# A change to a kernel

A Trainium2 kernel in Tile for eight cores. Each change is traced through the code before it is run; then its result is given, and at the end why.

## The inputs

From the reference program:

~~~python
D_MODEL = 1024
BATCH = 1
SEQ = 2048
DEPTH = 1
MLA_HEADS = 4
MLA_NOPE = 128
MLA_ROPE = 64
MLA_V = 128
Q_LORA = D_MODEL // 4
KV_LORA = D_MODEL // 8
MLA_QK = MLA_NOPE + MLA_ROPE
MLA_WIDTH = MLA_HEADS * MLA_V
DIFF_HEADS = 4
DIFF_D = 64
DIFF_V = 2 * DIFF_D
DIFF_QK_WIDTH = DIFF_HEADS * 2 * DIFF_D
DIFF_WIDTH = DIFF_HEADS * DIFF_V
MIX_WIDTH = MLA_WIDTH + DIFF_WIDTH
IN_WIDTH = Q_LORA + KV_LORA + MLA_ROPE + 2 * DIFF_QK_WIDTH + DIFF_WIDTH
SPLITS = (Q_LORA, Q_LORA + KV_LORA, Q_LORA + KV_LORA + MLA_ROPE,
          Q_LORA + KV_LORA + MLA_ROPE + DIFF_QK_WIDTH,
          Q_LORA + KV_LORA + MLA_ROPE + 2 * DIFF_QK_WIDTH)
D_FF = 4 * D_MODEL
N_BUCKETS = 32
MAX_DISTANCE = 128
ROPE_THETA = 10000.0
EPS = 1e-6
Q_BLOCK = 128
kernel_name = "hybrid_mla_diffattn_encoder_layer"
_drawn_inputs = setup_float32
def setup_float32(seed: int = 0) -> dict:
    key = jax.random.key(0)
    ks = jax.random.split(key, 24)
    f32 = jnp.float32
    def w(k, shape, fan_in):
        return jax.random.normal(k, shape, f32) * fan_in ** -0.5
    def gain(k, shape):
        return 1.0 + 0.02 * jax.random.normal(k, shape, f32)
    L = DEPTH
    return {
        "x": jax.random.normal(ks[0], (BATCH, SEQ, D_MODEL), f32),
        "attn_norm_w": gain(ks[1], (L, D_MODEL)),
        "w_in": w(ks[2], (L, D_MODEL, IN_WIDTH), D_MODEL),
        "q_a_norm_w": gain(ks[3], (L, Q_LORA)),
        "w_uq": w(ks[4], (L, Q_LORA, MLA_HEADS * MLA_QK), Q_LORA),
        "kv_a_norm_w": gain(ks[5], (L, KV_LORA)),
        "w_ukv": w(ks[6], (L, KV_LORA, MLA_HEADS * (MLA_NOPE + MLA_V)), KV_LORA),
        "mla_q_norm_w": gain(ks[7], (L, MLA_QK)),
        "mla_k_norm_w": gain(ks[8], (L, MLA_QK)),
        "diff_q_norm_w": gain(ks[9], (L, DIFF_D)),
        "diff_k_norm_w": gain(ks[10], (L, DIFF_D)),
        "lambda_q1": 0.1 * jax.random.normal(ks[11], (L, DIFF_D), f32),
        "lambda_k1": 0.1 * jax.random.normal(ks[12], (L, DIFF_D), f32),
        "lambda_q2": 0.1 * jax.random.normal(ks[13], (L, DIFF_D), f32),
        "lambda_k2": 0.1 * jax.random.normal(ks[14], (L, DIFF_D), f32),
        "diff_out_norm_w": gain(ks[15], (L, DIFF_V)),
        "w_out": w(ks[16], (L, MIX_WIDTH, D_MODEL), MIX_WIDTH),
        "mlp_norm_w": gain(ks[17], (L, D_MODEL)),
        "w_up": w(ks[18], (L, D_MODEL, D_FF), D_MODEL),
        "w_down": w(ks[19], (L, D_FF, D_MODEL), D_FF),
        "rel_bias": 0.5 * jax.random.normal(ks[20], (N_BUCKETS, DIFF_HEADS), f32),
    }
def setup_float32(seed=0):
    import zlib
    import numpy as np
    out = dict(_drawn_inputs(seed))
    spreads = {}
    factors = {'q_a_norm_w': 8.0,
     'kv_a_norm_w': 8.0,
     'mla_q_norm_w': 8.0,
     'mla_k_norm_w': 8.0,
     'diff_q_norm_w': 4.787,
     'diff_k_norm_w': 4.698,
     'lambda_k2': 2.838,
     'diff_out_norm_w': 27.606,
     'mlp_norm_w': 9.249}
    for name, (base, spread) in spreads.items():
        noise = np.random.default_rng([zlib.crc32(name.encode()), seed]).standard_normal(out[name].shape)
        drawn = base * np.exp(spread * noise) if base else spread * noise
        out[name] = __import__('jax').numpy.asarray(drawn.astype(out[name].dtype))
    for name, factor in factors.items():
        out[name] = (out[name] * factor).astype(out[name].dtype)
    return out
def setup_inputs():
    return {k: jnp.asarray(v).astype(jnp.bfloat16) for k, v in setup_float32(0).items()}
~~~

## The kernel

This version passes the check below. Parts that the changes do not touch are left out, as marked.

~~~python
import math
import ml_dtypes
import numpy as np
import concourse.bass as bass
from concourse import mybir
BF = mybir.dt.bfloat16
HF = mybir.dt.float16
F32 = mybir.dt.float32
AF = mybir.ActivationFunctionType
ALU = mybir.AluOpType
AX = mybir.AxisListType
EPS = 1e-6
ALL = [list(range(8))]
LAM_INIT = 0.2
# ... lines 15 to 20 stand in the diff
def input_shard_spec():
    return {"rel_bias": (None, ("core_a", "core_b"))}
def _bucket(rel):
# ... lines 24 to 35 left out
    cs = np.zeros((8, 128, 2, 2, 32), np.float32)
    mask = np.zeros((8, 64, 1024), np.float32)
    sel = np.zeros((8, 128, 2), np.float32)
# ... lines 39 to 62 left out
    oh = np.zeros((32, 512), np.float32)
    oh[_bucket(rel), np.arange(512)] = 1.0
# ... lines 65 to 73 left out
def kernel(tc, ins, outs):
    nc = tc.nc
    cs_np, mask_np, sel_np, one_np, oh_np, id_np, idh_np = _tables()
    cs_d = nc.inline_tensor(cs_np, name="c_cs")
    mask_d = nc.inline_tensor(mask_np, name="c_mask")
    sel_d = nc.inline_tensor(sel_np, name="c_sel")
    one_d = nc.inline_tensor(one_np, name="c_one")
    oh_d = nc.inline_tensor(oh_np, name="c_oh")
    idh_d = nc.inline_tensor(idh_np, name="c_idh")
    id_d = nc.inline_tensor(id_np, name="c_id")
    nc.scalar.preload_act_table_set("natural_log_exp_and_others")
    pid = nc.sync.partition_id()
    x = ins["x"][0]
    out = outs[0][0]
    def bc(ap, shape, axis):
        return ap.unsqueeze(axis).to_broadcast(shape)
    rcm = tc.sbuf_pool(name="rcv", bufs=1, side="right")
    rcv = rcm.__enter__()
    with tc.sbuf_pool(name="pers", bufs=1) as pers, tc.tile_pool(
        name="dr", bufs=1, space=bass.MemoryType.DRAM
    ) as dr:
        ident = pers.tile([128, 128], BF, name="ident")
        identh = pers.tile([128, 128], HF, name="identh")
        eps = pers.tile([128, 1], F32, name="eps")
        nln64 = pers.tile([128, 1], F32, name="nln64")
        gT = pers.tile([128, 32], F32, name="gT")
        wq = pers.tile([128, 4], F32, name="wq")
# ... lines 101 to 103 left out
        recvA = rcv.tile([128, 8, WA], HF, name="recvA")
        recvB = rcv.tile([128, 8, WB], HF, name="recvB")
        KD = [rcv.tile([128, 2, 2, 8, 64], HF, name=f"KD{m}") for m in range(2)]
        QD = [rcv.tile([128, 2, 8, 64], HF, name=f"QD{m}") for m in range(2)]
        QM = rcv.tile([128, 2, 8, 64], HF, name="QM")
        QRZ = [rcv.tile([128, 2, 8, 64], HF, name=f"QRZ{o}") for o in range(2)]
        mixT = [pers.tile([128, 2, 8, 64], HF, name=f"mixT{b}") for b in range(2)]
# ... lines 111 to 183 stand in the diff
            sA = sendA[:].rearrange("p (g h) f -> p g h f", h=2)
            sB = sendB[:].rearrange("p (g h) f -> p g h f", h=2)
            def gtile(name="gp"):
                return ps1.tile([128, 512], F32, name=name, tag="g", bufs=5)
            def ttile(name="tp"):
                return ps1.tile([128, 1024], HF, name=name, tag="t", bufs=3)
            def gains(lo, hi):
                tp = ps1.tile([128, 1024], BF, name="gtp", tag="t", bufs=3)
# ... lines 192 to 198 stand in the diff
                nc.scalar.activation(out=junk[:], in_=xt[t][:], func=AF.Square, scale=1.0 / 32, accum_out=rt[:, 0:1])
                nc.scalar.activation(out=rt[:, 0:1], in_=rt[:, 0:1], func=AF.Ln, bias=eps[:])
                nc.scalar.activation(out=rt[:, 1:2], in_=rt[:, 0:1], func=AF.Exp, scale=-0.5)
                xn = p1.tile([128, 1024], HF, name=f"xn{t}")
                nc.vector.tensor_scalar(out=xn[:], in0=xt[t][:], scalar1=rt[:, 1:2], scalar2=None, op0=ALU.mult)
                tp = ttile()
# ... lines 205 to 217 left out
            def proj(t, lo, w):
                ps = gtile()
                for k in range(8):
                    nc.tensor.matmul(
                        ps[:, :w], xT[:, k, t * 128:(t + 1) * 128], win[:, k, lo:lo + w], start=(k == 0), stop=(k == 7)
                    )
                return ps
            def dnorm(t, lo):
                ps = proj(t, lo, 512)
                sq = pw.tile([128, 512], F32, name="sq")
# ... lines 228 to 261 left out
            for t in range(2):
                ps = proj(t, 1472, 512)
                for h in range(2):
                    o = t if h == 0 else 1 - t
                    dst = sA[:, :, h, DV + o * 128:DV + o * 128 + 128]
                    src = ps[:].rearrange("p (g f) -> p g f", g=4)
                    if h == 0:
# ... lines 269 to 408 stand in the diff
            nc.vector.scalar_tensor_tensor(out=lrf[:, 3:4], in0=lrf[:, 2:3], scalar=sel[:, 0:1], in1=lrf[:, 1:2], op0=ALU.mult, op1=ALU.add)
            for m, pr in ((0, slice(64, 72)), (1, slice(0, 64))):
                nc.vector.tensor_scalar(out=KD[m][pr, 0].rearrange("p a b c -> p (a b c)"), in0=kmask[pr, :], scalar1=lrf[pr, 2:3], scalar2=8.0, op0=ALU.mult, op1=ALU.mult)
            tb = p1.tile([32, 128], BF, name="tb")
            nc.vector.tensor_copy(out=tb[:], in_=tab[:].to_broadcast([32, 128]))
            ps = gtile()
# ... lines 415 to 424 left out
            lp = p1.tile([128, 2, 64], F32, name="lp")
            nc.vector.tensor_tensor(out=lp[:], in0=lv[:, 0:4:2, :], in1=lv[:, 1:4:2, :], op=ALU.mult)
            l2 = p1.tile([128, 2], F32, name="l2")
# ... lines 428 to 448 stand in the diff
                return psa.tile([128, 1024], dt, name="tp2", tag="t", bufs=1)
            def emit_S(u, o):
                kind, t, m = u["kind"], u["t"], u["m"]
                j, blk = t % 4, t // 4
# ... lines 453 to 495 left out
            def emit_exp(u, o):
                nc.scalar.activation(
                    out=u["P"][:, o].transpose([0, 2, 1, 3]),
                    in_=u["S"][o][:].rearrange("p b (r i) -> p b r i", r=8),
                    func=AF.Exp,
                    scale=u["sc"],
# ... lines 502 to 509 stand in the diff
                    return
                n = 2 if kind == 1 else 1
                nc.vector.tensor_tensor(out=st[:, 0:n, 2], in0=st[:, 0:n, 0], in1=st[:, 0:n, 1], op=ALU.add)
                nc.vector.reciprocal(st[:, 0:n, 3], st[:, 0:n, 2])
                P = u["P"]
                rl2 = None
                if kind == 1:
# ... lines 517 to 522 left out
                    nc.vector.tensor_scalar(
                        out=rl2, in0=st[:, 0, 3:4], scalar1=st[:, 0, 3:4], scalar2=1.0 / 128, op0=ALU.mult, op1=ALU.mult
                    )
# ... lines 526 to 533 stand in the diff
                rv, off = (recvB, VV) if kind == 0 else (recvA, DV)
                if o == 0:
                    d["O"] = psa.tile([128, 512], F32, name="O", tag="O", bufs=1)
                O = d["O"][:, 0:128]
# ... lines 538 to 554 left out
            def emit_tail():
# ... lines 556 to 564 left out
                src = tp.rearrange("p (r i) -> p r i", r=2)
                if kind == 0:
                    nc.vector.tensor_copy(out=dst, in_=src)
                else:
                    nc.vector.tensor_scalar(out=dst, in0=src, scalar1=wq[:, 3:4], scalar2=None, op0=ALU.mult)
            def filler(eng):
# ... lines 571 to 578 stand in the diff
                    PT = ap_.tile([128, 8, 128], BF, name="PT", bufs=3)
                    flat = PT[:].rearrange("p a b -> p (a b)")
                    if eng == "v":
# ... lines 582 to 587 left out
            def exchange(blk):
                with tc.collective(replica_groups=ALL, shared_outs=[recv2[blk][:]], sems=1, stream=f"x{blk}") as cc:
                    (sm,) = cc.sems
                    cc.remote_dma_broadcast_einops(recv2[blk][:], send2[blk][:], remote_sem=sm, rearrange="R p S k f -> S p R k f")
                    cc.wait_inc(sm, 16, acquire=[recv2[blk][:]])
# ... lines 593 to 599 stand in the diff
                    for c in range(8):
                        kind, gg = c // 4, c % 4
# ... lines 602 to 610 left out
                return h2
            def h2tr(blk, h2):
# ... lines 613 to 619 stand in the diff
            MLA = lambda t: ("m", t)
            order = [DIFF(0), DIFF(1), DIFF(2), DIFF(3), MLA(0), DIFF(4), MLA(1), DIFF(5), MLA(2), DIFF(6), MLA(3), DIFF(7), MLA(4), MLA(5), MLA(6), MLA(7)]
            units = []
            for kd, t in order:
                if kd == "d":
                    st = None
                    for m in range(2):
                        units.append({"kind": 1, "t": t, "m": m, "sc": 0.125})
# ... lines 628 to 644 stand in the diff
                            u["P0"] = units[k - 1]["P"]
                        u["st"] = cur
# ... lines 647 to 655 left out
                    if u is not None:
                        emit_nm(u)
# ... lines 658 to 669 stand in the diff
            acm.__exit__(None, None, None)
            rcm.__exit__(None, None, None)
            with tc.sbuf_pool(name="mlpB", bufs=1, side="right") as mb:
# ... lines 673 to 688 left out
                def down(blk):
                    for n in range(2):
# ... lines 691 to 697 left out
                        with tc.collective(replica_groups=ALL, shared_outs=[ro[:]], sems=1, stream=f"o{blk}{n}") as cc:
                            (sm,) = cc.sems
                            cc.remote_dma_broadcast_einops(ro[:], osb[:], remote_sem=sm, repeat="R p f -> S p R f")
                            cc.wait_inc(sm, 16, acquire=[ro[:]])
# ... lines 702 to 704 left out
                with tc.manual_schedule(engines={ET.PE}):
                    up(0)
                    h2p = outproj(1)
                    h2tr(1, h2p)
# ... lines 709 to 711 stand in the diff
~~~

## The check

Each version is built for the chip and then run in the instruction-level simulator with its race detector on. The run must end, and the outputs must be finite and agree with the reference within bounds. A version can fail by a data race, a semaphore race, a deadlock, NaN or inf, wrong values, a read of memory that it has not written, or a refusal by the build. The simulator fills memory that was never written with NaN and refuses most reads of bytes that still belong to an earlier tile. Tile gives a tile its slot at its first write; tiles of one tag take their slots in the order in which the code first writes them, while other ready work may be reordered; a deadlock over slots is found when the kernel is built. The race detector takes semaphore waits and drains, with what follows from them, as order. Queue order serves between TensorE's matmuls and transposes, except in the row-tile case below; on another engine it does not order a compute instruction's write after an earlier compute instruction's read, whatever the distance. It also counts as data races, when nothing orders them, two engines on one PSUM bank and 32-partition quadrant, reads included; two matmuls from different row tiles of one tiling mode into one bank and quadrant; and two Pool instructions in which different Q7 cores both read or both write the same 16 partitions, the cores being counted from each operand's start partition. A wait on an engine's compute instruction covers its earlier compute instructions. Most reads of SBUF or PSUM bytes last written under another tensor's name are refused, padding included.

## Change 1, to the kernel above

~~~diff
--- before.py
+++ after.py
@@ -15,6 +15,7 @@
 WA = 640
 WB = 896
 NA = 8
+NPRE = 6
 ET = mybir.EngineType
 DK, DV, DQ = 0, 256, 512
 KN, KR, VV, QN, QR = 0, 256, 384, 640, 768
@@ -111,73 +112,77 @@
         xres = [pers.tile([128, 1024], BF, name=f"xres{b}") for b in range(2)]
         send2 = [rcv.tile([128, 8, 2, 64], HF, name=f"send2_{b}") for b in range(2)]
         recv2 = [pers.tile([128, 8, 2, 64], HF, name=f"recv2_{b}") for b in range(2)]
-        with tc.sbuf_pool(name="ph1", bufs=1) as p1, tc.sbuf_pool(name="ph1w", bufs=2) as pw, tc.psum_pool(
-            name="ps1", bufs=1
-        ) as ps1:
+        p1m = tc.sbuf_pool(name="ph1", bufs=1)
+        p1 = p1m.__enter__()
+        pwm = tc.sbuf_pool(name="ph1w", bufs=2)
+        pw = pwm.__enter__()
+        with tc.psum_pool(name="ps1", bufs=1) as ps1:
             xt = [p1.tile([128, 1024], BF, name=f"xt{t}") for t in range(2)]
+            win = p1.tile([128, 8, 1984], BF, name="win")
+            w_in = ins["w_in"][0].rearrange("(k p) f -> p k f", p=128)
+            rows = p1.tile([32, 128], BF, name="rows")
+            nc.vector.memset(rows[:], 0.0)
+            nc.scalar.dma_start(out=win[:, 0:4, 960:1472], in_=w_in[:, 0:4, 960:1472])
+            nc.scalar.dma_start(out=rows[0:8, :], in_=ins["attn_norm_w"][0].rearrange("(k p) -> k p", p=128))
+            nc.scalar.dma_start(out=identh[:], in_=idh_d[:])
+            nc.scalar.dma_start(out=ident[:], in_=id_d[:])
+            nc.scalar.dma_start(out=win[:, 4:8, 960:1472], in_=w_in[:, 4:8, 960:1472])
             for t in range(2):
                 for b in range(2):
                     nc.sync.dma_start(
                         out=xt[t][64 * b:64 * b + 64, :],
                         in_=x[bass.ds(pid * 64 + (t * 1024 + b * 512), 64), :],
                     )
-            nc.scalar.dma_start(out=ident[:], in_=id_d[:])
-            nc.scalar.dma_start(out=identh[:], in_=idh_d[:])
-            rows = p1.tile([32, 128], BF, name="rows")
-            nc.vector.memset(rows[:], 0.0)
-            nc.scalar.dma_start(out=rows[0:8, :], in_=ins["attn_norm_w"][0].rearrange("(k p) -> k p", p=128))
-            win = p1.tile([128, 8, 1984], BF, name="win")
-            w_in = ins["w_in"][0].rearrange("(k p) f -> p k f", p=128)
-            for lo, hi in ((960, 1472), (448, 960), (1472, 1984), (0, 448)):
+            for lo, hi in ((448, 960), (1472, 1984), (0, 448)):
                 nc.sync.dma_start(out=win[:, :, lo:hi], in_=w_in[:, :, lo:hi])
+            wukv = p1.tile([128, 1024], BF, name="wukv")
+            nc.sync.dma_start(out=wukv[:], in_=ins["w_ukv"][0])
             wuq = p1.tile([128, 2, 768], BF, name="wuq")
             nc.sync.dma_start(out=wuq[:], in_=ins["w_uq"][0].rearrange("(k p) f -> p k f", p=128))
-            wukv = p1.tile([128, 1024], BF, name="wukv")
-            nc.sync.dma_start(out=wukv[:], in_=ins["w_ukv"][0])
+            cs = p1.tile([128, 2, 2, 32], F32, name="cs")
+            kmask = p1.tile([128, 1024], BF, name="kmask")
+            sel = p1.tile([128, 2], F32, name="sel")
+            oh = p1.tile([32, 512], BF, name="oh")
+            tab = p1.tile([32, 1], BF, name="tab")
+            lr = p1.tile([128, 2], BF, name="lr")
+            lv = p1.tile([128, 4, 64], BF, name="lv")
+            nc.sync.dma_start(out=kmask[0:64, :], in_=mask_d[bass.ds(pid * 64, 64), :])
+            nc.sync.dma_start(out=kmask[64:72, :], in_=mask_d[bass.ds(pid * 64, 8), :])
+            nc.sync.dma_start(out=sel[:], in_=sel_d[bass.ds(pid * 128, 128), :])
+            nc.sync.dma_start(
+                out=cs[:].rearrange("p a b c -> p (a b c)"), in_=cs_d[bass.ds(pid * 128, 128), :]
+            )
+            for b in range(2):
+                for h in range(2):
+                    nc.sync.dma_start(
+                        out=xres[b][64 * h:64 * h + 64, :],
+                        in_=x[bass.ds(pid * 64 + (h * 1024 + b * 512), 64), :],
+                    )
             g = nc.gpsimd
+            for d in range(2):
+                sl = slice(64 * d, 64 * d + 64)
+                g.dma_start(out=rows[23:24, sl], in_=ins["diff_q_norm_w"][0:1, :])
+                g.dma_start(out=rows[24:25, sl], in_=ins["diff_k_norm_w"][0:1, :])
+                g.dma_start(out=rows[21:22, sl], in_=ins["mla_q_norm_w"][0:1, 128:192])
+                g.dma_start(out=rows[22:23, sl], in_=ins["mla_k_norm_w"][0:1, 128:192])
+            g.dma_start(out=rows[25:26, :], in_=ins["diff_out_norm_w"][0:1, :])
             g.dma_start(out=rows[8:16, :], in_=ins["mlp_norm_w"][0].rearrange("(k p) -> k p", p=128))
             g.dma_start(out=rows[16:18, :], in_=ins["q_a_norm_w"][0].rearrange("(k p) -> k p", p=128))
             g.dma_start(out=rows[18:19, :], in_=ins["kv_a_norm_w"][0:1, :])
             g.dma_start(out=rows[19:20, :], in_=ins["mla_q_norm_w"][0:1, 0:128])
             g.dma_start(out=rows[20:21, :], in_=ins["mla_k_norm_w"][0:1, 0:128])
-            for d in range(2):
-                sl = slice(64 * d, 64 * d + 64)
-                g.dma_start(out=rows[21:22, sl], in_=ins["mla_q_norm_w"][0:1, 128:192])
-                g.dma_start(out=rows[22:23, sl], in_=ins["mla_k_norm_w"][0:1, 128:192])
-                g.dma_start(out=rows[23:24, sl], in_=ins["diff_q_norm_w"][0:1, :])
-                g.dma_start(out=rows[24:25, sl], in_=ins["diff_k_norm_w"][0:1, :])
-            g.dma_start(out=rows[25:26, :], in_=ins["diff_out_norm_w"][0:1, :])
-            cs = p1.tile([128, 2, 2, 32], F32, name="cs")
-            nc.sync.dma_start(
-                out=cs[:].rearrange("p a b c -> p (a b c)"), in_=cs_d[bass.ds(pid * 128, 128), :]
-            )
-            kmask = p1.tile([128, 1024], BF, name="kmask")
-            nc.sync.dma_start(out=kmask[0:64, :], in_=mask_d[bass.ds(pid * 64, 64), :])
-            nc.sync.dma_start(out=kmask[64:72, :], in_=mask_d[bass.ds(pid * 64, 8), :])
-            sel = p1.tile([128, 2], F32, name="sel")
-            nc.sync.dma_start(out=sel[:], in_=sel_d[bass.ds(pid * 128, 128), :])
-            nc.scalar.dma_start(out=QD[1][0:64].rearrange("p a b c -> p (a b c)"), in_=one_d[:])
-            nc.scalar.dma_start(out=QD[0][64:72].rearrange("p a b c -> p (a b c)"), in_=one_d[0:8, :])
+            g.dma_start(out=oh[:], in_=oh_d[:])
+            g.dma_start(out=tab[:], in_=ins["rel_bias"][:, :])
+            g.dma_start(out=lr[:, 0:1], in_=ins["rel_bias"][15:16, :].to_broadcast([128, 1]))
+            g.dma_start(out=lr[:, 1:2], in_=ins["rel_bias"][31:32, :].to_broadcast([128, 1]))
+            g.dma_start(out=QD[1][0:64].rearrange("p a b c -> p (a b c)"), in_=one_d[:])
+            g.dma_start(out=QD[0][64:72].rearrange("p a b c -> p (a b c)"), in_=one_d[0:8, :])
+            for n, nm in enumerate(("lambda_q1", "lambda_k1", "lambda_q2", "lambda_k2")):
+                g.dma_start(out=lv[:, n, :], in_=ins[nm][0:1, :].to_broadcast([128, 64]))
             nc.gpsimd.memset(KD[1][0:64, 1], 0.0)
             nc.gpsimd.memset(KD[0][64:72, 1], 0.0)
             nc.gpsimd.memset(QRZ[0][64:128], 0.0)
             nc.gpsimd.memset(QRZ[1][0:64], 0.0)
-            oh = p1.tile([32, 512], BF, name="oh")
-            nc.scalar.dma_start(out=oh[:], in_=oh_d[:])
-            tab = p1.tile([32, 1], BF, name="tab")
-            nc.scalar.dma_start(out=tab[:], in_=ins["rel_bias"][:, :])
-            lr = p1.tile([128, 2], BF, name="lr")
-            nc.scalar.dma_start(out=lr[:, 0:1], in_=ins["rel_bias"][15:16, :].to_broadcast([128, 1]))
-            nc.scalar.dma_start(out=lr[:, 1:2], in_=ins["rel_bias"][31:32, :].to_broadcast([128, 1]))
-            lv = p1.tile([128, 4, 64], BF, name="lv")
-            for n, nm in enumerate(("lambda_q1", "lambda_k1", "lambda_q2", "lambda_k2")):
-                nc.scalar.dma_start(out=lv[:, n, :], in_=ins[nm][0:1, :].to_broadcast([128, 64]))
-            for b in range(2):
-                for h in range(2):
-                    nc.sync.dma_start(
-                        out=xres[b][64 * h:64 * h + 64, :],
-                        in_=x[bass.ds(pid * 64 + (h * 1024 + b * 512), 64), :],
-                    )
             nc.vector.memset(eps[:], EPS)
             sendA = p1.tile([128, 8, WA], HF, name="sendA")
             sendB = p1.tile([128, 8, WB], HF, name="sendB")
@@ -192,7 +197,7 @@
                 nc.tensor.transpose(tp[:, 0:32], rows[:, :], ident[0:32, 0:32])
                 nc.vector.tensor_copy(out=gT[:, lo:hi], in_=tp[:, lo:hi])
             gains(0, 8)
-            junk = p1.tile([128, 1024], F32, name="junk")
+            junk = p1.tile([128, 1024], BF, name="junk")
             xT = p1.tile([128, 8, 256], HF, name="xT")
             for t in range(2):
                 rt = p1.tile([128, 2], F32, name=f"r{t}")
@@ -269,140 +274,6 @@
                         nc.scalar.activation(out=dst, in_=src, func=AF.Copy)
                     else:
                         nc.vector.tensor_copy(out=dst, in_=src)
-            with tc.collective(replica_groups=ALL, shared_outs=[recvA[:]], sems=1) as cc:
-                (s,) = cc.sems
-                cc.remote_dma_broadcast_einops(recvA[:], sendA[:], remote_sem=s, rearrange="R p S f -> S p R f")
-                cc.wait_inc(s, 16, acquire=[recvA[:]])
-            for m in range(2):
-                pr = slice(64 * m, 64 * m + 64)
-                nc.gpsimd.tensor_copy(out=QD[m][pr], in_=recvA[pr, :, DQ:DQ + 128].rearrange("p r (b i) -> p b r i", b=2))
-                for o in range(2):
-                    nc.vector.tensor_copy(out=KD[m][pr, o], in_=recvA[pr, :, DK + o * 128:DK + o * 128 + 128].rearrange("p r (b i) -> p b r i", b=2))
-            ckT = p1.tile([128, 2, 384], HF, name="ckT")
-            kr32 = [p1.tile([128, 64], F32, name=f"kr32_{t}") for t in range(2)]
-            krr = [p1.tile([128, 64], F32, name=f"krr_{t}") for t in range(2)]
-            sk = [p1.tile([128, 3], F32, name=f"sk_{t}") for t in range(2)]
-            def rope(dst, src, t, n):
-                c = cs[:, t, 0, :].unsqueeze(1).unsqueeze(1).to_broadcast([128, n, 2, 32])
-                s_ = cs[:, t, 1, :].unsqueeze(1).unsqueeze(1).to_broadcast([128, n, 2, 32])
-                a = pw.tile([128, 4, 2, 32], F32, name="ropea")
-                b = pw.tile([128, 4, 2, 32], F32, name="ropeb")
-                nc.gpsimd.tensor_tensor(out=a[:, :n], in0=src, in1=c, op=ALU.mult)
-                nc.gpsimd.tensor_tensor(out=b[:, :n], in0=src, in1=s_, op=ALU.mult)
-                nc.gpsimd.tensor_tensor(out=dst[:, :, 0, :], in0=a[:, :n, 0, :], in1=b[:, :n, 1, :], op=ALU.subtract)
-                nc.gpsimd.tensor_tensor(out=dst[:, :, 1, :], in0=a[:, :n, 1, :], in1=b[:, :n, 0, :], op=ALU.add)
-            for t in range(2):
-                ps = proj(t, 0, 448)
-                st = sk[t]
-                nc.scalar.activation(out=junk[:, 0:256], in_=ps[:, 0:256], func=AF.Square, scale=1.0 / 16, accum_out=st[:, 0:1])
-                nc.scalar.activation(out=junk[:, 256:384], in_=ps[:, 256:384], func=AF.Square, scale=128.0 ** -0.5, accum_out=st[:, 1:2])
-                nc.scalar.activation(out=junk[:, 384:448], in_=ps[:, 384:448], func=AF.Square, accum_out=st[:, 2:3])
-                f = pw.tile([128, 2], F32, name="fck")
-                nc.scalar.activation(out=f[:], in_=st[:, 0:2], func=AF.Ln, bias=eps[:])
-                nc.scalar.activation(out=f[:], in_=f[:], func=AF.Exp, scale=-0.5)
-                ckn = pw.tile([128, 384], HF, name="ckn")
-                nc.vector.tensor_scalar(out=ckn[:, 0:256], in0=ps[:, 0:256], scalar1=f[:, 0:1], scalar2=None, op0=ALU.mult)
-                nc.vector.tensor_scalar(out=ckn[:, 256:384], in0=ps[:, 256:384], scalar1=f[:, 1:2], scalar2=None, op0=ALU.mult)
-                nc.vector.tensor_copy(out=kr32[t][:], in_=ps[:, 384:448])
-                rope(krr[t][:].rearrange("p (n a b) -> p n a b", n=1, a=2), kr32[t][:].rearrange("p (n a b) -> p n a b", n=1, a=2), t, 1)
-                tp = ttile()
-                for c in range(3):
-                    nc.tensor.transpose(tp[:, c * 128:(c + 1) * 128], ckn[:, c * 128:(c + 1) * 128], identh[:])
-                nc.vector.tensor_tensor(
-                    out=ckT[:, t, :].rearrange("p (c i) -> p c i", c=3),
-                    in0=tp[:, 0:384].rearrange("p (c i) -> p c i", c=3),
-                    in1=bc(gT[:, 16:19], [128, 3, 128], 2),
-                    op=ALU.mult,
-                )
-            for t in range(2):
-                knn = pw.tile([128, 512], HF, name="knn")
-                krn = pw.tile([128, 4, 2, 64], HF, name="krn")
-                ssk = pw.tile([128, 4], F32, name="ssk")
-                kps = []
-                for hp in range(2):
-                    ps = gtile()
-                    kps.append(ps)
-                    nc.tensor.matmul(ps[:], ckT[:, t, 256:384], wukv[:, hp * 512:(hp + 1) * 512], start=True, stop=True)
-                    v4 = ps[:].rearrange("p (a b) -> p a b", a=2)
-                    sq = pw.tile([128, 512], F32, name="sq")
-                    nc.scalar.activation(out=sq[:, 0:256].rearrange("p (a b) -> p a b", a=2), in_=v4[:, :, 0:128], func=AF.Square)
-                    nc.vector.tensor_reduce(out=ssk[:, 2 * hp:2 * hp + 2], in_=sq[:, 0:256].rearrange("p (a b) -> p a b", a=2), axis=AX.X, op=ALU.add)
-                    for h in range(2):
-                        o = t if h == 0 else 1 - t
-                        dst = sB[:, 2 * hp:2 * hp + 2, h, VV + o * 128:VV + o * 128 + 128]
-                        if h == 0:
-                            nc.scalar.activation(out=dst, in_=v4[:, :, 128:256], func=AF.Copy)
-                        else:
-                            nc.vector.tensor_copy(out=dst, in_=v4[:, :, 128:256])
-                nc.vector.tensor_scalar(out=ssk[:], in0=ssk[:], scalar1=sk[t][:, 2:3], scalar2=1.0 / 192, op0=ALU.add, op1=ALU.mult)
-                nc.scalar.activation(out=ssk[:], in_=ssk[:], func=AF.Ln, bias=eps[:])
-                nc.scalar.activation(out=ssk[:], in_=ssk[:], func=AF.Exp, scale=-0.5)
-                for hp in range(2):
-                    nc.vector.tensor_tensor(
-                        out=knn[:, hp * 256:(hp + 1) * 256].rearrange("p (a b) -> p a b", a=2),
-                        in0=kps[hp][:].rearrange("p (a b) -> p a b", a=2)[:, :, 0:128],
-                        in1=bc(ssk[:, 2 * hp:2 * hp + 2], [128, 2, 128], 2),
-                        op=ALU.mult,
-                    )
-                for d in range(2):
-                    nc.gpsimd.tensor_tensor(
-                        out=krn[:, :, d, :],
-                        in0=krr[t][:].unsqueeze(1).to_broadcast([128, 4, 64]),
-                        in1=bc(ssk[:], [128, 4, 64], 2),
-                        op=ALU.mult,
-                    )
-                tp = ttile()
-                for c in range(4):
-                    nc.tensor.transpose(tp[:, c * 128:(c + 1) * 128], knn[:, c * 128:(c + 1) * 128], identh[:])
-                    nc.tensor.transpose(tp[:, 512 + c * 128:512 + (c + 1) * 128], krn[:, c].rearrange("p d f -> p (d f)"), identh[:])
-                for h in range(2):
-                    o = t if h == 0 else 1 - t
-                    nc.vector.tensor_copy(out=sB[:, :, h, KN + o * 128:KN + o * 128 + 128], in_=tp[:, 0:512].rearrange("p (g f) -> p g f", g=4))
-                    pr = slice(64 * o, 64 * o + 64)
-                    nc.vector.tensor_copy(out=sB[pr, :, h, KR:KR + 128], in_=tp[pr, 512:1024].rearrange("p (g f) -> p g f", g=4))
-            for t in range(2):
-                qnn = pw.tile([128, 512], HF, name="qnn")
-                q32 = pw.tile([128, 4, 2, 32], F32, name="q32")
-                qrr = pw.tile([128, 4, 2, 2, 32], HF, name="qrr")
-                for hp in range(2):
-                    ps = gtile()
-                    for k in range(2):
-                        nc.tensor.matmul(ps[:, 0:384], ckT[:, t, k * 128:(k + 1) * 128], wuq[:, k, hp * 384:(hp + 1) * 384], start=(k == 0), stop=(k == 1))
-                    v3 = ps[:, 0:384].rearrange("p (a b) -> p a b", a=2)
-                    sq = pw.tile([128, 512], F32, name="sq")
-                    nc.scalar.activation(out=sq[:, 0:384], in_=ps[:, 0:384], func=AF.Square)
-                    ssq = pw.tile([128, 2], F32, name="ssq")
-                    nc.vector.tensor_reduce(out=ssq[:], in_=sq[:, 0:384].rearrange("p (a b) -> p a b", a=2), axis=AX.X, op=ALU.add)
-                    nc.scalar.activation(out=ssq[:], in_=ssq[:], func=AF.Ln, scale=1.0 / 192, bias=eps[:])
-                    nc.scalar.activation(out=ssq[:], in_=ssq[:], func=AF.Exp, scale=-0.5)
-                    nc.vector.tensor_tensor(
-                        out=qnn[:, hp * 256:(hp + 1) * 256].rearrange("p (a b) -> p a b", a=2),
-                        in0=v3[:, :, 0:128],
-                        in1=bc(ssq[:], [128, 2, 128], 2),
-                        op=ALU.mult,
-                    )
-                    nc.vector.tensor_tensor(
-                        out=q32[:, 2 * hp:2 * hp + 2].rearrange("p a b c -> p a (b c)"),
-                        in0=v3[:, :, 128:192],
-                        in1=bc(ssq[:], [128, 2, 64], 2),
-                        op=ALU.mult,
-                    )
-                rope(qrr[:, :, 0], q32[:], t, 4)
-                nc.gpsimd.tensor_copy(out=qrr[:, :, 1], in_=qrr[:, :, 0])
-                tp = ttile()
-                for c in range(4):
-                    nc.tensor.transpose(tp[:, c * 128:(c + 1) * 128], qnn[:, c * 128:(c + 1) * 128], identh[:])
-                    nc.tensor.transpose(tp[:, 512 + c * 128:512 + (c + 1) * 128], qrr[:, c].rearrange("p d a b -> p (d a b)"), identh[:])
-                nc.vector.tensor_scalar(out=sB[:, :, t, QN:QN + 128], in0=tp[:, 0:512].rearrange("p (g f) -> p g f", g=4), scalar1=wq[:, 0:1], scalar2=None, op0=ALU.mult)
-                nc.vector.tensor_scalar(out=sB[:, :, t, QR:QR + 128], in0=tp[:, 512:1024].rearrange("p (g f) -> p g f", g=4), scalar1=wq[:, 1:2], scalar2=None, op0=ALU.mult)
-            with tc.collective(replica_groups=ALL, shared_outs=[recvB[:]], sems=1) as cc:
-                (s,) = cc.sems
-                cc.remote_dma_broadcast_einops(recvB[:], sendB[:], remote_sem=s, rearrange="R p S f -> S p R f")
-                cc.wait_inc(s, 16, acquire=[recvB[:]])
-            nc.gpsimd.tensor_copy(out=QM[:], in_=recvB[:, :, QN:QN + 128].rearrange("p r (b i) -> p b r i", b=2))
-            for o in range(2):
-                pr = slice(64 * o, 64 * o + 64)
-                nc.gpsimd.tensor_copy(out=QRZ[o][pr], in_=recvB[pr, :, QR:QR + 128].rearrange("p r (b i) -> p b r i", b=2))
             lrf = p1.tile([128, 4], F32, name="lrf")
             nc.vector.tensor_copy(out=lrf[:, 0:2], in_=lr[:])
             nc.vector.tensor_tensor(out=lrf[:, 2:3], in0=lrf[:, 0:1], in1=lrf[:, 1:2], op=ALU.subtract)
@@ -428,21 +299,32 @@
             nc.vector.tensor_reduce(out=l2[:], in_=lp[:], axis=AX.X, op=ALU.add)
             nc.scalar.activation(out=l2[:], in_=l2[:], func=AF.Exp)
             nc.vector.tensor_scalar(out=nlam[:], in0=l2[:, 1:2], scalar1=l2[:, 0:1], scalar2=-LAM_INIT, op0=ALU.subtract, op1=ALU.add)
+            with tc.collective(replica_groups=ALL, shared_outs=[recvA[:]], sems=1, stream="xa") as cc:
+                (s,) = cc.sems
+                cc.remote_dma_broadcast_einops(recvA[:], sendA[:], remote_sem=s, rearrange="R p S f -> S p R f")
+                cc.wait_inc(s, 16, acquire=[recvA[:]])
         acm = tc.sbuf_pool(name="att", bufs=2, side="right")
         ap_ = acm.__enter__()
-        with tc.sbuf_pool(name="wts", bufs=1) as wp, tc.sbuf_pool(name="mlp", bufs=1) as mp, tc.psum_pool(
-            name="psA", bufs=1
-        ) as psa:
-            wo = wp.tile([128, 8, 1024], BF, name="wo")
-            wup = wp.tile([128, 8, 4096], BF, name="wup")
-            wdnA = wp.tile([128, NA, 1024], BF, name="wdnA")
-            nc.sync.dma_start(out=wo[:], in_=ins["w_out"][0].rearrange("(k p) f -> p k f", p=128))
-            wu_v = ins["w_up"][0].rearrange("(k p) f -> p k f", p=128)
-            for c in range(8):
-                nc.sync.dma_start(out=wup[:, :, c * 512:(c + 1) * 512], in_=wu_v[:, :, c * 512:(c + 1) * 512])
+        with tc.psum_pool(name="psA", bufs=1) as psa:
+            wp = mp = mb = None
+            wmp, mmp = tc.sbuf_pool(name="wts", bufs=1), tc.sbuf_pool(name="mlp", bufs=1)
+            def load_weights():
+                nonlocal wp, mp
+                pwm.__exit__(None, None, None)
+                p1m.__exit__(None, None, None)
+                wp = wmp.__enter__()
+                mp = mmp.__enter__()
+                wo = wp.tile([128, 8, 1024], BF, name="wo")
+                wup = wp.tile([128, 8, 4096], BF, name="wup")
+                wdnA = wp.tile([128, NA, 1024], BF, name="wdnA")
+                nc.sync.dma_start(out=wo[:], in_=ins["w_out"][0].rearrange("(k p) f -> p k f", p=128))
+                wu_v = ins["w_up"][0].rearrange("(k p) f -> p k f", p=128)
+                for c in range(8):
+                    nc.sync.dma_start(out=wup[:, :, c * 512:(c + 1) * 512], in_=wu_v[:, :, c * 512:(c + 1) * 512])
+                for c in range(NA // 4):
+                    nc.sync.dma_start(out=wdnA[:, c * 4:(c + 1) * 4, :], in_=wd_v[:, c * 4:(c + 1) * 4, :])
+                return wo, wup, wdnA
             wd_v = ins["w_down"][0].rearrange("(k p) f -> p k f", p=128)
-            for c in range(NA // 4):
-                nc.sync.dma_start(out=wdnA[:, c * 4:(c + 1) * 4, :], in_=wd_v[:, c * 4:(c + 1) * 4, :])
             def stile(name="S"):
                 return psa.tile([128, 2, 512], F32, name=name, tag="S", bufs=3)
             def ttile2(dt):
@@ -502,8 +384,164 @@
                     bias=u["mx"][:, 2:3],
                     accum_out=u["st"][:, u["m"], o:o + 1],
                 )
+            def recvA_copies():
+                for m in range(2):
+                    pr = slice(64 * m, 64 * m + 64)
+                    nc.gpsimd.tensor_copy(out=QD[m][pr], in_=recvA[pr, :, DQ:DQ + 128].rearrange("p r (b i) -> p b r i", b=2))
+                    for o in range(2):
+                        src = recvA[pr, :, DK + o * 128:DK + o * 128 + 128].rearrange("p r (b i) -> p b r i", b=2)
+                        if o == 0:
+                            nc.vector.tensor_copy(out=KD[m][pr, o], in_=src)
+                        else:
+                            nc.scalar.activation(out=KD[m][pr, o], in_=src, func=AF.Copy)
+            ckT = p1.tile([128, 2, 384], HF, name="ckT")
+            kr32 = [p1.tile([128, 64], F32, name=f"kr32_{t}") for t in range(2)]
+            krr = [p1.tile([128, 64], F32, name=f"krr_{t}") for t in range(2)]
+            sk = [p1.tile([128, 3], F32, name=f"sk_{t}") for t in range(2)]
+            tmp = {}
+            def rope(dst, src, t, n):
+                c = cs[:, t, 0, :].unsqueeze(1).unsqueeze(1).to_broadcast([128, n, 2, 32])
+                s_ = cs[:, t, 1, :].unsqueeze(1).unsqueeze(1).to_broadcast([128, n, 2, 32])
+                a = pw.tile([128, 4, 2, 32], F32, name="ropea")
+                b = pw.tile([128, 4, 2, 32], F32, name="ropeb")
+                nc.gpsimd.tensor_tensor(out=a[:, :n], in0=src, in1=c, op=ALU.mult)
+                nc.gpsimd.tensor_tensor(out=b[:, :n], in0=src, in1=s_, op=ALU.mult)
+                nc.gpsimd.tensor_tensor(out=dst[:, :, 0, :], in0=a[:, :n, 0, :], in1=b[:, :n, 1, :], op=ALU.subtract)
+                nc.gpsimd.tensor_tensor(out=dst[:, :, 1, :], in0=a[:, :n, 1, :], in1=b[:, :n, 0, :], op=ALU.add)
+            def c_a(t):
+                ps = stile("cp")[:, 0, :]
+                for k in range(8):
+                    nc.tensor.matmul(
+                        ps[:, 0:448], xT[:, k, t * 128:(t + 1) * 128], win[:, k, 0:448], start=(k == 0), stop=(k == 7)
+                    )
+                st = sk[t]
+                nc.scalar.activation(out=junk[:, 0:256], in_=ps[:, 0:256], func=AF.Square, scale=1.0 / 16, accum_out=st[:, 0:1])
+                nc.scalar.activation(out=junk[:, 256:384], in_=ps[:, 256:384], func=AF.Square, scale=128.0 ** -0.5, accum_out=st[:, 1:2])
+                nc.scalar.activation(out=junk[:, 384:448], in_=ps[:, 384:448], func=AF.Square, accum_out=st[:, 2:3])
+                f = pw.tile([128, 2], F32, name="fck")
+                nc.scalar.activation(out=f[:], in_=st[:, 0:2], func=AF.Ln, bias=eps[:])
+                nc.scalar.activation(out=f[:], in_=f[:], func=AF.Exp, scale=-0.5)
+                nc.vector.tensor_copy(out=kr32[t][:], in_=ps[:, 384:448])
+                ckn = pw.tile([128, 384], HF, name="ckn")
+                nc.vector.tensor_scalar(out=ckn[:, 0:256], in0=ps[:, 0:256], scalar1=f[:, 0:1], scalar2=None, op0=ALU.mult)
+                nc.vector.tensor_scalar(out=ckn[:, 256:384], in0=ps[:, 256:384], scalar1=f[:, 1:2], scalar2=None, op0=ALU.mult)
+                rope(krr[t][:].rearrange("p (n a b) -> p n a b", n=1, a=2), kr32[t][:].rearrange("p (n a b) -> p n a b", n=1, a=2), t, 1)
+                tmp["ckn", t] = ckn
+            def c_b(t):
+                ckn = tmp["ckn", t]
+                tp = ttile2(HF)
+                for c in range(3):
+                    nc.tensor.transpose(tp[:, c * 128:(c + 1) * 128], ckn[:, c * 128:(c + 1) * 128], identh[:])
+                nc.vector.tensor_tensor(
+                    out=ckT[:, t, :].rearrange("p (c i) -> p c i", c=3),
+                    in0=tp[:, 0:384].rearrange("p (c i) -> p c i", c=3),
+                    in1=bc(gT[:, 16:19], [128, 3, 128], 2),
+                    op=ALU.mult,
+                )
+            def kv_a(t):
+                knn = pw.tile([128, 512], HF, name="knn")
+                krn = pw.tile([128, 4, 2, 64], HF, name="krn")
+                ssk = pw.tile([128, 4], F32, name="ssk")
+                ps = stile("kvp")
+                for hp in range(2):
+                    nc.tensor.matmul(ps[:, hp, :], ckT[:, t, 256:384], wukv[:, hp * 512:(hp + 1) * 512], start=True, stop=True)
+                v4 = ps[:].rearrange("p h (a b) -> p (h a) b", a=2)
+                sq = pw.tile([128, 4, 128], F32, name="sq")
+                nc.scalar.activation(out=sq[:], in_=v4[:, :, 0:128], func=AF.Square)
+                nc.vector.tensor_reduce(out=ssk[:], in_=sq[:], axis=AX.X, op=ALU.add)
+                nc.vector.tensor_scalar(out=ssk[:], in0=ssk[:], scalar1=sk[t][:, 2:3], scalar2=1.0 / 192, op0=ALU.add, op1=ALU.mult)
+                nc.scalar.activation(out=ssk[:], in_=ssk[:], func=AF.Ln, bias=eps[:])
+                nc.scalar.activation(out=ssk[:], in_=ssk[:], func=AF.Exp, scale=-0.5)
+                for h in range(2):
+                    o = t if h == 0 else 1 - t
+                    dst = sB[:, :, h, VV + o * 128:VV + o * 128 + 128]
+                    if h == 0:
+                        nc.scalar.activation(out=dst, in_=v4[:, :, 128:256], func=AF.Copy)
+                    else:
+                        src = sB[:, :, 0, VV + t * 128:VV + t * 128 + 128]
+                        nc.gpsimd.tensor_copy(out=dst, in_=src)
+                nc.vector.tensor_tensor(
+                    out=knn[:].rearrange("p (a b) -> p a b", a=4), in0=v4[:, :, 0:128], in1=bc(ssk[:], [128, 4, 128], 2), op=ALU.mult
+                )
+                for d in range(2):
+                    nc.gpsimd.tensor_tensor(
+                        out=krn[:, :, d, :],
+                        in0=krr[t][:].unsqueeze(1).to_broadcast([128, 4, 64]),
+                        in1=bc(ssk[:], [128, 4, 64], 2),
+                        op=ALU.mult,
+                    )
+                tmp["kn", t] = (knn, krn)
+            def kv_b(t):
+                knn, krn = tmp["kn", t]
+                tp = ttile2(HF)
+                for c in range(4):
+                    nc.tensor.transpose(tp[:, c * 128:(c + 1) * 128], knn[:, c * 128:(c + 1) * 128], identh[:])
+                for c in range(4):
+                    nc.tensor.transpose(tp[:, 512 + c * 128:512 + (c + 1) * 128], krn[:, c].rearrange("p d f -> p (d f)"), identh[:])
+                for h in range(2):
+                    o = t if h == 0 else 1 - t
+                    dst = sB[:, :, h, KN + o * 128:KN + o * 128 + 128]
+                    src = tp[:, 0:512].rearrange("p (g f) -> p g f", g=4)
+                    if h == 0:
+                        nc.vector.tensor_copy(out=dst, in_=src)
+                    else:
+                        nc.gpsimd.tensor_copy(out=dst, in_=sB[:, :, 0, KN + t * 128:KN + t * 128 + 128])
+                    pr = slice(64 * o, 64 * o + 64)
+                    nc.scalar.activation(out=sB[pr, :, h, KR:KR + 128], in_=tp[pr, 512:1024].rearrange("p (g f) -> p g f", g=4), func=AF.Copy)
+            def q_a(t):
+                qnn = pw.tile([128, 512], HF, name="qnn")
+                q32 = pw.tile([128, 4, 2, 32], F32, name="q32")
+                qrr = pw.tile([128, 4, 2, 2, 32], HF, name="qrr")
+                ps = stile("qp")
+                for hp in range(2):
+                    for k in range(2):
+                        nc.tensor.matmul(ps[:, hp, 0:384], ckT[:, t, k * 128:(k + 1) * 128], wuq[:, k, hp * 384:(hp + 1) * 384], start=(k == 0), stop=(k == 1))
+                sq = pw.tile([128, 2, 384], F32, name="sqq", bufs=1)
+                nc.scalar.activation(out=sq[:], in_=ps[:, :, 0:384], func=AF.Square)
+                ssq = pw.tile([128, 4], F32, name="ssq")
+                nc.vector.tensor_reduce(out=ssq[:], in_=sq[:].rearrange("p h (a b) -> p (h a) b", a=2), axis=AX.X, op=ALU.add)
+                nc.scalar.activation(out=ssq[:], in_=ssq[:], func=AF.Ln, scale=1.0 / 192, bias=eps[:])
+                nc.scalar.activation(out=ssq[:], in_=ssq[:], func=AF.Exp, scale=-0.5)
+                for hp in range(2):
+                    v3 = ps[:, hp, 0:384].rearrange("p (a b) -> p a b", a=2)
+                    nc.vector.tensor_tensor(
+                        out=q32[:, 2 * hp:2 * hp + 2].rearrange("p a b c -> p a (b c)"),
+                        in0=v3[:, :, 128:192],
+                        in1=bc(ssq[:, 2 * hp:2 * hp + 2], [128, 2, 64], 2),
+                        op=ALU.mult,
+                    )
+                    nc.vector.tensor_tensor(
+                        out=qnn[:, hp * 256:(hp + 1) * 256].rearrange("p (a b) -> p a b", a=2),
+                        in0=v3[:, :, 0:128],
+                        in1=bc(ssq[:, 2 * hp:2 * hp + 2], [128, 2, 128], 2),
+                        op=ALU.mult,
+                    )
+                rope(qrr[:, :, 0], q32[:], t, 4)
+                nc.gpsimd.tensor_copy(out=qrr[:, :, 1], in_=qrr[:, :, 0])
+                tmp["q", t] = (qnn, qrr)
+            def q_b(t):
+                qnn, qrr = tmp["q", t]
+                tp = ttile2(HF)
+                for c in range(4):
+                    nc.tensor.transpose(tp[:, c * 128:(c + 1) * 128], qnn[:, c * 128:(c + 1) * 128], identh[:])
+                for c in range(4):
+                    nc.tensor.transpose(tp[:, 512 + c * 128:512 + (c + 1) * 128], qrr[:, c].rearrange("p d a b -> p (d a b)"), identh[:])
+                nc.vector.tensor_scalar(out=sB[:, :, t, QN:QN + 128], in0=tp[:, 0:512].rearrange("p (g f) -> p g f", g=4), scalar1=wq[:, 0:1], scalar2=None, op0=ALU.mult)
+                nc.scalar.activation(out=sB[:, :, t, QR:QR + 128], in_=tp[:, 512:1024].rearrange("p (g f) -> p g f", g=4), func=AF.Copy, scale=wq[:, 1:2])
+            def xb():
+                with tc.collective(replica_groups=ALL, shared_outs=[recvB[:]], sems=1, stream="xb") as cc:
+                    (sm,) = cc.sems
+                    cc.remote_dma_broadcast_einops(recvB[:], sendB[:], remote_sem=sm, rearrange="R p S f -> S p R f")
+                    cc.wait_inc(sm, 16, acquire=[recvB[:]])
+            def xb2():
+                nc.gpsimd.tensor_copy(out=QM[:], in_=recvB[:, :, QN:QN + 128].rearrange("p r (b i) -> p b r i", b=2))
+                for o in range(2):
+                    pr = slice(64 * o, 64 * o + 64)
+                    nc.gpsimd.tensor_copy(out=QRZ[o][pr], in_=recvB[pr, :, QR:QR + 128].rearrange("p r (b i) -> p b r i", b=2))
+            btasks = [lambda f=f, t=t: f(t) for f, t in ((c_a, 0), (c_a, 1), (c_b, 0), (c_b, 1), (kv_a, 0), (q_a, 0), (kv_b, 0), (q_b, 0), (kv_a, 1), (q_a, 1), (kv_b, 1), (q_b, 1))]
+            btasks += [xb, lambda: None, lambda: None, xb2]
             pvq = []
-            late = []
+            step = {"k": 0}
             def emit_post(u):
                 st, kind = u["st"], u["kind"]
                 if kind == 1 and u["m"] == 0:
@@ -526,8 +564,8 @@
                     for o in range(2):
                         nc.gpsimd.tensor_tensor(out=P[:, o], in0=P[:, o], in1=u["P0"][:, o], op=ALU.add)
                 d = {"P": P, "t": u["t"], "kind": kind, "rl": st[:, 0, 3:4], "rl2": rl2}
-                pvq.append((d, 0))
-                pvq.append((d, 1))
+                pvq.append((d, 0, step["k"] + (2 if kind else 1)))
+                pvq.append((d, 1, step["k"] + (2 if kind else 1)))
             state = {"av": None, "tail": None, "n": 0}
             def emit_av(d, o, PT):
                 kind = d["kind"]
@@ -571,8 +609,8 @@
                 prev = state["av"]
                 state["av"] = None
                 emit_tail()
-                if pvq:
-                    d, o = pvq.pop(0)
+                if pvq and pvq[0][2] <= step["k"]:
+                    d, o, _ = pvq.pop(0)
                     tp = ttile2(BF)
                     for rr in range(8):
                         nc.tensor.transpose(tp[:, rr * 128:(rr + 1) * 128], d["P"][:, o, rr].rearrange("p b i -> p (b i)"), ident[:])
@@ -593,7 +631,7 @@
                 nc.gpsimd.tensor_copy(out=mixT[blk][:], in_=recv2[blk][:].transpose([0, 2, 1, 3]))
             x2s, h2Ts, uTs = {}, {}, {}
             def outproj(blk):
-                x2 = mp.tile([128, 1024], F32, name=f"x2_{blk}")
+                x2 = (mp if blk == 0 else mb).tile([128, 1024], F32, name=f"x2_{blk}")
                 x2s[blk] = x2
                 ps = stile("op")
                 for n in range(2):
@@ -613,7 +651,7 @@
                 tp = ttile2(HF)
                 for k in range(8):
                     nc.tensor.transpose(tp[:, k * 128:(k + 1) * 128], h2[:, k * 128:(k + 1) * 128], identh[:])
-                h2T = mp.tile([128, 8, 128], HF, name=f"h2T{blk}")
+                h2T = (mp if blk == 0 else mb).tile([128, 8, 128], HF, name=f"h2T{blk}")
                 nc.vector.tensor_tensor(out=h2T[:], in0=tp[:].rearrange("p (k c) -> p k c", k=8), in1=bc(gT[:, 8:16], [128, 8, 128], 2), op=ALU.mult)
                 h2Ts[blk] = h2T
             DIFF = lambda t: ("d", t)
@@ -628,17 +666,20 @@
                 else:
                     units.append({"kind": 0, "t": t, "m": 0, "sc": 192.0 ** -0.5})
             with tc.manual_schedule(engines={ET.PE, ET.DVE, ET.Activation, ET.Pool}):
+                for _ in range(NPRE):
+                    btasks.pop(0)()
+                recvA_copies()
                 prev = None
                 cur = None
-                xdone = 0
                 h2p = None
                 for k in range(len(units) + 3):
+                    step["k"] = k
                     u = units[k] if k < len(units) else None
                     if u is not None:
                         kind, m = u["kind"], u["m"]
                         u["S"] = []
                         u["mx"] = ap_.tile([128, 4], F32, name="mx", bufs=4)
-                        u["P"] = ap_.tile([128, 2, 8, 2, 64], BF, name=f"P{kind}{m}")
+                        u["P"] = ap_.tile([128, 2, 8, 2, 64], BF, name=f"P{kind}{m}", bufs=3 if (m or kind == 0) else 2)
                         if m == 0:
                             cur = ap_.tile([128, 2, 4], F32, name="st", bufs=6)
                         else:
@@ -658,12 +699,19 @@
                     if prev is not None:
                         emit_post(prev)
                     prev = u
-                    if k == 20:
+                    for _ in range(2 if k < 4 else 1):
+                        if not btasks:
+                            continue
+                        btasks.pop(0)()
+                        if not btasks:
+                            wo, wup, wdnA = load_weights()
+                    if k == 21:
                         exchange(0)
-                    if k == 23:
+                    if k == 24:
                         h2p = outproj(0)
-                    if k == 24:
+                    if k == 25:
                         h2tr(0, h2p)
+                step["k"] = 99
                 while pvq or state["av"] or state["tail"]:
                     filler("a")
                 exchange(1)
@@ -709,3 +757,5 @@
                     up(1)
                     down(0)
                     down(1)
+            mmp.__exit__(None, None, None)
+            wmp.__exit__(None, None, None)
~~~

### Trace

1. The diff, hunk by hunk.
 - `NPRE = 6` is added.
 - `ph1` and `ph1w` are opened by hand. Loads move between the sync, scalar and gpsimd queues, and `win[:, :, 960:1472]` is split in two.
 - `junk` becomes BF.
 - The inline c/kv/q work and the B exchange leave the `ps1` region; the A exchange moves behind the lambda work with stream "xa".
 - `load_weights()` closes `ph1w` and `ph1`, then opens `wts` and `mlp`.
 - `c_a` to `q_b`, `xb`, `xb2` and `recvA_copies` are added, using tags "S" and "t" of `psA`.
 - `pvq` entries carry a ready step, and the filler tests it.
 - `x2_1` and `h2T1` move to `mb`; P gets 2 or 3 buffers; exchange(0), outproj(0) and h2tr(0) move one step later; the two pools are closed at the end.

2. Loads. `win` columns 960:1472 come from scalar for k 0:4 and 4:8; 448:960, 1472:1984 and 0:448 come from sync. All 1984 columns are written. `rows` is memset before its DMAs, and rows 8 to 25 are written from gpsimd before `gains(0, 8)` in the code. `kmask`, `sel`, `cs`, `oh`, `tab`, `lr` and `lv` keep one writer each. The DMAs moved to gpsimd were plain copies on HWDGE, so they need no cast there. `QD[1][0:64]` and `QD[0][64:72]` are disjoint from the `pr` rows that `recvA_copies` writes.

3. `junk` in BF: is a reduction now narrow? The sums go to `accum_out=st[:, 0:1]` and `rt[:, 0:1]`, both F32, and `emit_exp` likewise pairs BF P with its own `accum_out`. The BF data in `junk` is not read in the printed lines.

4. Task order. `btasks` has 12 + 4 = 16 entries. Six run first: c_a 0, c_a 1, c_b 0, c_b 1, kv_a 0, q_a 0. Then k=0 runs kv_b 0, q_b 0; k=1 kv_a 1, q_a 1; k=2 kv_b 1, q_b 1; k=3 `xb` and an empty task; k=4 an empty task; k=5 `xb2`, then `load_weights`. Units 0 to 7 are DIFF; the first MLA unit is k=8. So QM, QRZ and recvB are ready in program order before their first reader.

5. Are all of `sendB`'s 896 columns written before `xb`?
 - KN: for h=0, o=t, the vector engine writes; for h=1 Pool copies `sB[:, :, 0, KN + t * 128...]`, the bytes just written, to offset 1-t. Over both t, 0:256 is full for both h.
 - VV follows the same pattern, with scalar writing h=0.
 - KR: t=0 gives h0 rows 0:64 and h1 rows 64:128; t=1 gives the other halves.
 - QN and QR use index t.
 Everything is covered. Pool touches only SBUF here, at start partition 0, so its cores keep their own partitions.

6. Shapes. `v4` merges h stride 512 and a stride 256 into four heads; `ssk[:, 2*hp+a]` matches. In `q_a` each hp has its own bank, 384 columns fit, and `ssq[:, 2*hp:2*hp+2]` selects the same heads as before. The two `start=True` groups are in different banks, so neither clears the other's bits. `wq[:, 1:2]` as an ACT scale is a per-partition pointer, which the Trainium skill's page on ScalarE activation LUTs allows.

7. PSUM. "S" is 3 × 4096 bytes = 6 banks, "t" 1, "O" 1: eight. Can scalar and vector meet in one bank? In `kv_a` scalar reads `v4[:, :, 128:256]` while vector reads `v4[:, :, 0:128]`; in `kv_b` and `q_b` both read `tp`. The Trainium skill's PSUM page makes even two reads a collision, but Tile serializes same-bank pairs of two engines within a tensor, so the waits exist.

8. Slot deadlock on "S"? `emit_post` follows `emit_nm` directly, so `emit_exp` stands in the left-out lines before it and probably serves the previous unit. At the end of step k, two S slots may then be held. At k=1 `kvp` takes the third, and all its readers are emitted inside `kv_a`; `qp` follows and can take the slot that `kvp` frees, since slots come from a free pool. The next unit's S(0) can take it again. Only strict rotation would close a cycle here. "t" has one buffer, and every task reads its `tp` out before returning.

9. `ph1w` slots: ckn 0 and 1 use two and are read in c_b; knn, krn, qnn and qrr of t=1 are the second of two. `sqq` has one buffer, and both its accesses lie inside `q_a`. No wait points forward.

10. The `pvq` gate, taking one filler per o, two a step (left out, but the old exchange step fits it). A DIFF m=1 unit k posts at k+1 and is ready at k+3; MLA is ready at k+2. Unit 1 pops at step 4 and unit 7's P writes at step 8. Units 7 and 8 pop at 10 and 11; 16 and 17 at 19 and 20; 19, 20, 21 at 22, 23, 24. P00's tightest reuse is unit 23, written at 24 over unit 20, which popped at 23. That holds.

11. Is `send2[0]` complete at exchange(0)? Unit 17 is MLA(3). Its second half pops in the last filler of step 20, its AV goes out in the first filler of 21 and its tail in the second; exchange(0) stands after them. The shift from 20 to 21 matches the later pop. `step["k"] = 99` lets the drain loop end.

12. Pools. The left stack is pers, ph1, ph1w; the right rcv, att. `pwm` then `p1m` exit in order, then wts and mlp enter. No printed line reads a ph1 tile after k=5; gT, wq, xres and nlam outlive it. `sendB` bytes reused by the weights wait for the tile release, which depends on all accessors, the remote DMA included. `mb` is assigned before outproj(1), and `nonlocal` covers wp and mp.

13. Space before k=5, in bytes. rcv known 47104. att: P 8 × 4096 = 32768, PT 6144, known small tiles about 400. pers known about 13100. ph1 known about 83800. ph1w known: about 10100 × 2 plus 3072, near 23300. Sum about 206600 of roughly 212992. Left-out tiles, those of `dnorm`, the bias code and pers among them, must fit in about 6400. This total cannot be formed; it remains the open risk. After k=5 ph1 and ph1w are gone and weights take 98304, which is smaller than the two together.

14. Weighing. No ordering, coverage or slot fault follows from the printed lines. The riskiest new access is Pool's read of `sB[:, :, 0, VV + t * 128...]`, closed by the scalar write of the same columns at h=0. The leading remaining failure would be a refusal for space, then a deadlock over "S". The forecast is a pass.

Verdict before the run: it passes the check (chance of passing: 71 in 100).

### Result

The version passed the check.

## Why change 1 passed

A near version deadlocked:

~~~text
concourse.bass_interp.DeadlockException: Deadlock detected!
Tile P00_1574 (needed by I-1633, InstActivation from kernel.py::379) is waiting for a slot of tag 'P00' (without tag= or offset=, a tile's tag is its name) of pool 'att' (bufs=2); all of that tag's slots are held by P00_1462, P00_1536.
Tile S_1660 (needed by I-1661, InstMatmult from kernel.py::340) is waiting for a slot of tag 'S' (without tag= or offset=, a tile's tag is its name) of pool 'psA' (bufs=3); all of that tag's slots are held by S_1576, S_1594, S_1627.
If the tiles on a line above must be live at the same time, raise bufs= for their tag or give some of them another tag.
[cut]
~~~

From that version to this one (the hunks that bear on the fault; 5 others are left out):

~~~diff
--- before.py
+++ after.py
@@ -680,5 +680,5 @@
                         u["S"] = []
                         u["mx"] = ap_.tile([128, 4], F32, name="mx", bufs=4)
-                        u["P"] = ap_.tile([128, 2, 8, 2, 64], BF, name=f"P{kind}{m}", bufs=3 if m else 2)
+                        u["P"] = ap_.tile([128, 2, 8, 2, 64], BF, name=f"P{kind}{m}", bufs=3 if (m or kind == 0) else 2)
                         if m == 0:
                             cur = ap_.tile([128, 2, 4], F32, name="st", bufs=6)
~~~

The place most likely to break is the run of MLA units 20 to 23, which share tag `P00`. The gate `pvq[0][2] <= step["k"]` delays their transposes: unit 19 pops at step 22, unit 20 at 23, unit 21 at 24.

The near version had `bufs=3 if m else 2`, so `P00` had two slots. By the id spacing, the holders P00_1462 and P00_1536 are likely units 20 and 21, and P00_1574 is unit 22. Its exp, I-1633, falls between S_1627 and S_1660, so it is emitted in step 23 after unit 23's first S.

That exp needs a `P00` slot, and the first to come free is unit 20's, after the last of its transposes. With one filler per o, its transposes for o=1 stand on PE after unit 23's second S, S_1660. S_1660 needs an S slot, and S_1576 and S_1594, likely unit 22's, wait for the blocked exp and the one behind it; S_1627, unit 23's first S, waits for a still later exp. PE is in a manual schedule, so the cycle closes.

With `bufs=3 if (m or kind == 0) else 2`, unit 22 takes the third slot, and unit 23's exp in step 24 reuses unit 20's, popped at 23.

The kernel before the change had only the pool's two buffers, but popped with `if pvq:` and no gate. The deciding rule, that a first write waits for a free slot of its tag, comes from the message.

On a chip. No chip run of this version is shown, and a pass in the simulator leaves that open.

The trace in hindsight. The forecast was right. Step 10 decided it: unit 20 pops at 23, before unit 23's P is written at 24, which needs three slots. The recount agrees.

Step 2 is false in "keep one writer each": `kmask` and `lr` have two DMAs each, `lv` four, on disjoint bytes.

Step 8 rested on left-out lines and "probably"; the near message's I-1633 confirms that exp serves the previous unit. Its choice of slots from a free pool was a guess that the build's success bears out. Step 10's one filler per o also rested on left-out lines. Step 13's open space total is settled by the build.

To carry over. When a change delays the consumer of a multi-buffered tile, find the longest run of units sharing one tag and count the steps from first write to last read. Check that the slots cover it on an engine whose order is fixed.
